# A change to a kernel

A Trainium2 kernel in raw Bass. Each change is traced through the code before it is run; then its result is given, and at the end why.

## The inputs

From the reference program:

~~~python
D_MODEL = 1024
BATCH = 1
SEQ = 1024
DEPTH = 1
RET_HEADS = 4
RET_DK = 128
RET_DV = 256
RET_CHUNK = 128
NSA_HEADS = 8
NSA_KV_GROUPS = 2
NSA_GROUP_HEADS = NSA_HEADS // NSA_KV_GROUPS
NSA_DK = 64
CMP_BLOCK = 32
CMP_STRIDE = 16
CMP_HIDDEN = 256
SEL_BLOCK = 64
SEL_TOPK = 8
WINDOW = 512
D_FF = 2816
CONV_W = 3
EPS = 1e-6
NEG = -1e30
FORCE = 1e9
IN_SIZES = (RET_HEADS * RET_DK, RET_HEADS * RET_DK, RET_HEADS * RET_DV, RET_HEADS * RET_DV,
            NSA_HEADS * NSA_DK,
            NSA_KV_GROUPS * NSA_DK, NSA_KV_GROUPS * NSA_DK, NSA_KV_GROUPS * NSA_DK,
            NSA_KV_GROUPS * NSA_DK, NSA_KV_GROUPS * NSA_DK, NSA_KV_GROUPS * NSA_DK,
            3 * NSA_HEADS, D_MODEL, D_MODEL)
N_IN = sum(IN_SIZES)
_first_inputs = first_inputs
_narrow_inputs = first_inputs
D_MIX = D_MODEL
D_RWKV = D_MIX // 2
D_S5 = D_MIX - D_RWKV
RWKV_HEAD = 64
N_RWKV_HEADS = D_RWKV // RWKV_HEAD
LORA_W = 64
LORA_A = 64
LORA_G = 128
S5_CH = 16
S5_STATE = 64
def setup_inputs(seed=0):
    out = dict(first_inputs(seed))
    for name, value in second_inputs(seed + 1).items():
        if name != "x":
            out[name + "_2"] = value
    return out
def setup_inputs(seed=0):
    import zlib
    import numpy as np
    out = dict(_drawn_inputs(seed))
    spreads = {}
    factors = {'cmp_b1_v': 3.581,
     'b_ada_2': 8.0,
     'rw_w2_2': 8.0,
     'rw_a0_2': 8.0,
     'rw_a2_2': 4.957,
     'rw_k_k_2': 23.07,
     'rw_k_a_2': 7.902,
     'rw_lnx_w_2': 32.166,
     'rw_lnx_b_2': 200.0,
     's5_a_re_2': 64.0,
     's5_a_im_2': 64.0,
     's5_log_dt_2': 64.0,
     's5_b_re_2': 64.0,
     's5_b_im_2': 64.0,
     's5_c_re_2': 64.0,
     's5_c_im_2': 64.0,
     's5_b_glu_2': 28.746,
     's5_gain_2': 24.631}
    for name, (base, spread) in spreads.items():
        noise = np.random.default_rng([zlib.crc32(name.encode()), seed]).standard_normal(out[name].shape)
        drawn = base * np.exp(spread * noise) if base else spread * noise
        out[name] = __import__('jax').numpy.asarray(drawn.astype(out[name].dtype))
    for name, factor in factors.items():
        out[name] = (out[name] * factor).astype(out[name].dtype)
    return out
~~~

## The kernel

This version passes the check below. Parts that the changes do not touch are left out, as marked.

~~~python
from contextlib import ExitStack, contextmanager
import numpy as np
import concourse.bass as bass
from concourse import mybir
P = 128
F32 = mybir.dt.float32
F32R = mybir.dt.float32r
ACT = mybir.ActivationFunctionType
ALU = mybir.AluOpType
AX = mybir.AxisListType.X
S = 1024
D = 1024
KD = D // P
NT = S // P
HALF = 512
NH = S // HALF
# ... lines 17 to 24 left out
NSA_H, NSA_G, NSA_D = 8, 2, 64
NC_PAD, N_CMP = 64, 63
CMP_LEN, CMP_STRIDE, CMP_HID = 32, 16, 256
N_BLK, SEL_K = 16, 8
# ... lines 29 to 39 left out
    def at(self, name, kib, shape, dtype=F32):
        return self.nc.alloc_sbuf_tensor_at(name, shape, dtype, offset=ARENA + int(kib * KB))
@contextmanager
def phase(nc, names, banks=()):
    with ExitStack() as ctx:
        sems = {n: nc.alloc_semaphore(name=f"{n}_{nc.next_id()}") for n in names.split()}
# ... lines 46 to 50 left out
class Steps:
    def __init__(self, eng, sem, base=0):
        self.eng, self.sem, self.base, self.n = eng, sem, base, 0
    def do(self, ins):
        self.n += 1
        ins.then_inc(self.sem, 1)
        return ins
    def wait(self):
        self.eng.wait_ge(self.sem, self.base + self.n)
    def link(self, ins):
        self.do(ins)
        self.wait()
def both(names):
    return " ".join(f"{n}{b}" for n in names.split() for b in range(2)) + " "
# ... lines 65 to 78 left out
def gemm(nc, mem, name, n_units, k_tiles, weight, rhs, epilogue, at, extra="", norm=None):
    raw = [mem.at(f"{name}_raw{b}", at + 4 * b, [P, KD, P]) for b in range(2)]
# ... lines 81 to 87 left out
    with phase(nc, names, banks) as (block, s, ps):
# ... lines 89 to 92 left out
        def _(sp):
            def load(p, b):
                sp.wait_ge(s[f"split_done{b}"], p)
                sp.dma_start(raw[b][:, 0:k_tiles, :], weight(2 * p + b)).then_inc(s[f"weight_loaded{b}"], 16)
            pairs(sp, n_units, load)
        @block.gpsimd
        def _(pool):
            def split(p, b):
                pool.wait_ge(s[f"weight_loaded{b}"], 16 * p + 16)
                pool.wait_ge(s[f"products_done{b}"], p)
                pool_high(nc, w_hi[b][:, 0:k_tiles, :], raw[b][:, 0:k_tiles, :], mem.one).then_inc(s[f"hi_done{b}"], 1)
                pool.wait_ge(s[f"hi_done{b}"], p + 1)
                nc.gpsimd.tensor_tensor(w_lo[b][:, 0:k_tiles, :], raw[b][:, 0:k_tiles, :], w_hi[b][:, 0:k_tiles, :],
                                        ALU.subtract).then_inc(s[f"split_done{b}"], 1)
            pairs(pool, n_units, split, norm.pool_part if norm else None)
        @block.tensor
        def _(pe):
            first = [True]
            def products(p, b):
                pe.wait_ge(s[f"split_done{b}"], p + 1)
                pe.wait_ge(s[f"acc_read{b}"], p)
                ready = (lambda k: norm.ready(pe, k)) if norm and first else None
                first.clear()
                three_pass(nc, acc[b], w_hi[b], w_lo[b], hi, lo, k_tiles, ready=ready).then_inc(s[f"products_done{b}"], 1)
            pairs(pe, n_units, products)
# ... lines 118 to 121 left out
    last = None
# ... lines 123 to 151 left out
    rows = [mem.at(f"prm_rows{r}", 112 + r, [P, P]) for r in range(PRM_ROWS)]
# ... lines 153 to 160 left out
        def _(sp):
            sp.dma_start(ident[:], ins["k_ident"]).then_inc(s["const_loaded"], 16)
            for i in range(NT):
                b = i % 2
                if i >= 2:
                    sp.wait_ge(s[f"turned{b}"], i // 2)
                sp.dma_start(xin[b][:], x[i]).then_inc(s[f"x_loaded{b}"], 16)
        @block.scalar
        def _(act):
            act.wait_ge(s["rows_zero"], PRM_ROWS)
            for name, n in VECTORS:
                r, at = divmod(PRM[name], P)
                act.dma_start(rows[r][at:at + n, :], flat(ins[name]).rearrange("(r p) -> r p", p=P)).then_inc(s["rows_loaded"], 16)
# ... lines 174 to 189 left out
        def _(dve):
            for r in range(PRM_ROWS):
                nc.vector.memset(rows[r][:], 0.0).then_inc(s["rows_zero"], 1)
            nc.vector.memset(env["ones"][:], 1.0)
            for i in range(NT):
                b = i % 2
                dve.wait_ge(s[f"turned{b}"], i // 2 + 1)
                nc.vector.tensor_copy(xT[:, :, i * P:(i + 1) * P], turn[b][:]).then_inc(s[f"copied{b}"], 1)
            dve.wait_ge(s["rows_turned"], 1)
            nc.vector.tensor_copy(prm[:, 0:PRM_ROWS * P], ps["rowsT"][:].rearrange("p r c -> p (r c)"))
RMS_SEMS = "squared0 squared1 summed total rstd_done norm_step hi_done lo_done mid_done modulated "
def rms_programs(nc, mem, env, block, s, tot, name, at, tails):
# ... lines 202 to 208 left out
    def _(act):
        for k in range(KD):
            b = k % 2
            if k >= 2:
                act.wait_ge(s["summed"], k - 1)
            nc.scalar.activation(sq[b][:], xT[:, k, :], ACT.Square).then_inc(s[f"squared{b}"], 1)
        act.wait_ge(s["norm_step"], 2)
        nc.scalar.activation(rstd[:], rstd[:], ACT.Sqrt).then_inc(s["rstd_done"], 1)
        if act_tail:
            act_tail(act)
    @block.vector
    def _(dve):
# ... lines 221 to 228 left out
        steps = Steps(dve, s["norm_step"])
# ... lines 230 to 234 left out
    def _(pe):
        pe.wait_ge(s["summed"], KD)
        for t in range(NH):
            last = nc.tensor.matmul(tot[:, t, :], ones[:], sums[:, t * HALF:(t + 1) * HALF], start=True, stop=True)
        last.then_inc(s["total"], 1)
        if pe_tail:
            pe_tail(pe)
class SplitNorm:
    def __init__(self, nc, mem, env, name, gain=None, scale=None, shift=None):
        self.nc, self.mem, self.env, self.name, self.gain, self.scale, self.shift = nc, mem, env, name, gain, scale, shift
# ... lines 245 to 269 left out
    def pool_part(self, pool):
        nc, hi, lo = self.nc, self.env["hi"], self.env["lo"]
        for k in range(KD):
            pool.wait_ge(self.s["hi_done"], k + 1)
            nc.gpsimd.tensor_tensor(lo[:, k, :], self.mid[k % 2][:], hi[:, k, :], ALU.subtract).then_inc(self.s["lo_done"], 1)
# ... lines 275 to 288 left out
    rows = [mem.at(f"{name}_rows{b}", 128 + 4 * b, [P, D]) for b in range(2)]
# ... lines 290 to 317 left out
        def _(sp):
            for i in range(NT):
                b = i % 2
                sp.wait_ge(s[f"rows_copied{b}"], i // 2 + 1)
                sp.dma_start(o[i], rows[b][:]).then_inc(s[f"row_stored{b}"], 16)
            for b in range(2):
                sp.wait_ge(s[f"row_stored{b}"], 16 * (NT // 2))
def store_epilogue(nc, mem, name, at, n_units, dst, step=1):
    stage = [mem.at(f"{name}_stage{b}", at + 4 * b, [P, S]) for b in range(2)]
    half = lambda b, h: stage[b][:].rearrange("p (j h m) -> p h m j", h=NH, j=step)[:, h]
    chunks = lambda b, h, acc: acc[b][:, h, :].rearrange("p (m j) -> p m j", j=step)
    def epilogue(block, s, acc, ps):
        @block.scalar
        def _(act):
            def copy(p, b):
                act.wait_ge(s[f"products_done{b}"], p + 1)
                act.wait_ge(s[f"stored{b}"], 16 * p)
                nc.scalar.activation(half(b, 0), chunks(b, 0, acc), ACT.Copy).then_inc(s[f"epilogue_a{b}"], 1)
                act.wait_ge(s[f"epilogue_a{b}"], p + 1)
                act.wait_ge(s[f"acc_read{b}"], p + 1)
                act.dma_start(dst[bass.ds((2 * p + b) * P, P), :], stage[b][:]).then_inc(s[f"stored{b}"], 16)
            pairs(act, n_units, copy)
            act.wait_ge(s["stored0"], 16 * ((n_units + 1) // 2))
            act.wait_ge(s["stored1"], 16 * (n_units // 2))
        @block.vector
        def _(dve):
            def copy(p, b):
                dve.wait_ge(s[f"products_done{b}"], p + 1)
                dve.wait_ge(s[f"stored{b}"], 16 * p)
                dve.wait_ge(s[f"epilogue_a{b}"], p + 1)
                nc.vector.tensor_copy(half(b, 1), chunks(b, 1, acc)).then_inc(s[f"acc_read{b}"], 1)
            pairs(dve, n_units, copy)
    return epilogue
def residual_gemm(nc, mem, env, name, weight, rhs, k_tiles, gate=None):
# ... lines 352 to 354 left out
        def _(dve):
            def add(p, b):
                dve.wait_ge(s[f"products_done{b}"], p + 1)
                u = 2 * p + b
                x = xT[:, bass.ds(u, 1), :].rearrange("p k (h t) -> p (k h) t", h=NH)
                if gate is None:
                    nc.vector.tensor_tensor(x, x, acc[b][:], ALU.add).then_inc(s[f"acc_read{b}"], 1)
                else:
                    nc.vector.scalar_tensor_tensor(out=x, in0=acc[b][:], scalar=prm[:, bass.ds(gate + u, 1)], in1=x,
                                                   op0=ALU.mult, op1=ALU.add).then_inc(s[f"acc_read{b}"], 1)
            pairs(dve, KD, add)
# ... lines 366 to 369 left out
def feed_forward(nc, mem, env, name, up, down, kind, norm, gate=None):
    xT, prm, hi, lo = env["xT"], env["prm"], env["hi"], env["lo"]
    C = FT // 2
    at = 104
    raw = [mem.at(f"{name}_raw{b}", at + 4 * b, [P, KD, P]) for b in range(2)]
# ... lines 375 to 388 left out
    with phase(nc, names, banks) as (block, s, ps):
# ... lines 390 to 406 left out
        def _(sp):
            def load_up(c, j):
                for i in range(2):
                    sp.wait_ge(s[f"up_split{i}"], 2 * c + j)
                    sp.dma_start(raw[i][:], up(i, 2 * c + j)).then_inc(s[f"up_loaded{i}"], 16)
            def load_down(d):
                sp.wait_ge(s["down_split"], d)
                sp.dma_start(d_raw[:], down(d)).then_inc(s["down_loaded"], 16)
            turns(sp, load_up, load_down)
        @block.gpsimd
        def _(pool):
            def split_up(c, j):
                for i in range(2):
                    pool.wait_ge(s[f"up_loaded{i}"], 32 * c + 16 * (j + 1))
                    pool.wait_ge(s[f"up_done{i}"], 2 * c + j)
                    pool_high(nc, w_hi[i][:], raw[i][:], mem.one).then_inc(s[f"up_hi{i}"], 1)
                    pool.wait_ge(s[f"up_hi{i}"], 2 * c + j + 1)
                    nc.gpsimd.tensor_tensor(w_lo[i][:], raw[i][:], w_hi[i][:], ALU.subtract).then_inc(s[f"up_split{i}"], 1)
            def split_down(d):
                pool.wait_ge(s["down_loaded"], 16 * d + 16)
                pool.wait_ge(s["chunk_done"], d)
                pool_high(nc, d_hi[:], d_raw[:], mem.one).then_inc(s["down_hi"], 1)
                pool.wait_ge(s["down_hi"], d + 1)
                nc.gpsimd.tensor_tensor(d_lo[:], d_raw[:], d_hi[:], ALU.subtract).then_inc(s["down_split"], 1)
            turns(pool, split_up, split_down, norm.pool_part)
        @block.tensor
        def _(pe):
            first = [True]
# ... lines 435 to 451 left out
        def _(dve):
            def hidden(c, j):
# ... lines 454 to 456 left out
                if kind == "conv":
                    steps = Steps(dve, s["vector_step"], f * 2)
# ... lines 459 to 471 left out
            def split_low(c, j):
                dve.wait_ge(s["g_hi_done"], 2 * c + j + 1)
                nc.vector.tensor_tensor(g_lo[:, j, :], prod[j][:], g_hi[:, j, :], ALU.subtract).then_inc(s["g_split"], 1)
# ... lines 475 to 517 left out
def retention(nc, mem, env, projT, ins):
# ... lines 519 to 533 left out
    on = [mem.at(f"ret_on{q}", 183 + q, [P, RET_DV]) for q in range(2)]
# ... lines 535 to 543 left out
    with phase(nc, names, banks) as (block, s, ps):
        turn, score, outp, y = ([ps[f"{n}0"], ps[f"{n}1"]] for n in ("turn", "score", "out", "y"))
        def heads(eng, body):
            pairs(eng, RET_H, body)
# ... lines 548 to 550 left out
        def _(sp):
            sp.dma_start(dmask[:], ins["k_dmask"].rearrange("h m c -> m h c")).then_inc(s["consts"], 16)
            sp.dma_start(xi[:], ins["k_xi"]).then_inc(s["consts"], 16)
            sp.dma_start(col[:], ins["k_retcol"]).then_inc(s["consts"], 16)
            def load(p, b):
                h = 2 * p + b
                sp.wait_ge(s[f"head_done{b}"], p)
                sp.dma_start(qT[b][:], projT[bass.ds((RQ + h) * P, P), :]).then_inc(s[f"head_loaded{b}"], 16)
                sp.dma_start(kT[b][:], projT[bass.ds((RK + h) * P, P), :]).then_inc(s[f"head_loaded{b}"], 16)
                sp.dma_start(vT[b][:], projT[bass.ds((RV + 2 * h) * P, 2 * P), :].rearrange("(e p) t -> p e t", p=P)).then_inc(s[f"head_loaded{b}"], 16)
                sp.dma_start(gT[b][:], projT[bass.ds((RG + 2 * h) * P, 2 * P), :].rearrange("(e p) t -> p e t", p=P)).then_inc(s[f"gates_loaded{b}"], 16)
            heads(sp, load)
# ... lines 563 to 628 left out
        def _(pool):
            pool.wait_ge(s["consts"], 48)
            def head(p, b):
                pool.wait_ge(s[f"head_loaded{b}"], 48 * p + 48)
                for n in range(NCH):
                    q, m = n % 2, use(p, b, n)
                    if n == 0:
                        pool.wait_ge(s["zeta_done"], 2 * p + b + 1)
                    pool.wait_ge(s[f"out_done{q}"], m)
                    nc.gpsimd.tensor_tensor(qx[q][:], qT[b][:, n * P:(n + 1) * P], xi_h[b][:], ALU.mult).then_inc(s[f"q_scaled{q}"], 1)
            heads(pool, head)
        @block.vector
        def _(dve):
# ... lines 642 to 647 left out
            def state(p, b, n):
# ... lines 649 to 652 left out
                steps = Steps(dve, s["vector_step"], (16 * p + 8 * b + n) * 3)
# ... lines 654 to 663 left out
            def normed(p, b, n):
# ... lines 665 to 668 left out
                nc.vector.tensor_scalar(on[q][:], outp[q][:, 0:RET_DV], st[:, 6:7], st[:, 10:11], ALU.subtract, ALU.mult).then_inc(s[f"normed{q}"], 1)
# ... lines 670 to 677 left out
            def head(p, b):
# ... lines 679 to 694 left out
                        gated(p, b, n - 2)
                normed(p, b, NCH - 1)
                gated(p, b, NCH - 2)
                gated(p, b, NCH - 1)
                dve.wait_ge(s["y_gated0"], use(p, b, NCH))
                dve.wait_ge(s["y_gated1"], use(p, b, NCH))
                nc.vector.tensor_scalar(hi[:, bass.ds(2 * h, 2), :], y32[b][:], 1.0, None, ALU.mult).then_inc(s[f"high_done{b}"], 1)
                dve.wait_ge(s[f"high_done{b}"], p + 1)
                nc.vector.tensor_tensor(lo[:, bass.ds(2 * h, 2), :], y32[b][:], hi[:, bass.ds(2 * h, 2), :], ALU.subtract).then_inc(s[f"head_done{b}"], 1)
            heads(dve, head)
def nsa_buffers(mem):
# ... lines 706 to 711 stand in the diff
        vc=mem.at("nsa_vc", 128.5, [P, NSA_G, NSA_D]),
        gates=mem.at("nsa_gates", 129, [P, NT, N_GATE]),
        slopes=mem.at("nsa_slopes", 130, [P, NSA_H]),
        o=mem.at("nsa_o", 56, [P, NT, NSA_H * NSA_D]),
        dist=mem.at("nsa_dist", 88, [P, 2 * S - P], F32R),
        dwin=mem.at("nsa_dwin", 95.5, [P, WINDOW + P], F32R),
        dcmp=mem.at("nsa_dcmp", 98, [P, NT, NC_PAD], F32R),
        cmask=mem.at("nsa_cmask", 100, [P, NT, NC_PAD]),
    )
def nsa_prepare(nc, mem, env, N, projT, ins):
    LP = CMP_LEN // 2
    prm, ident = env["prm"], env["ident"]
    scale = NSA_D ** -0.5
    w1 = [mem.at(f"cmp_w1{j}", 131 + 16 * j, [P, LP, CMP_HID]) for j in range(2)]
    src = [[mem.at(f"cmp_src{j}{g}", 163 + 8 * j + 4 * g, [P, S]) for g in range(NSA_G)] for j in range(2)]
    shifted = [mem.at(f"cmp_shift{i}", 195 + 4 * i, [P, NSA_G, NC_PAD, CMP_STRIDE // 2]) for i in range(2)]
    w2 = mem.at("cmp_w2", 203, [P, 2, 2, NSA_D])
    pos = mem.at("cmp_pos", 204, [LP, 2, P])
    posT = mem.at("cmp_posT", 205, [P, 2, LP])
    hid = mem.at("cmp_hid", 205.5, [P, 2, NSA_G, NC_PAD])
    kraw = mem.at("nsa_kraw", 40, [P, 2, NSA_G, S])
# ... lines 733 to 738 left out
    with phase(nc, names, banks) as (block, s, ps):
        @block.sync
        def _(sp):
            for j, name in enumerate(("cmp_w1_k", "cmp_w1_v")):
                sp.dma_start(w1[j][:], ins[name].rearrange("a (l p) n -> (a p) l n", p=P)).then_inc(s["w1a" if j == 0 else "w1b"], 16)
        @block.scalar
        def _(act):
            for j, name in enumerate(("cmp_pos_k", "cmp_pos_v")):
                act.dma_start(pos[:, j, :], ins[name].rearrange("a (l q) d -> (a l) (q d)", q=2)).then_inc(s["pos_in"], 16)
            for j, t in enumerate((KCR, VCR)):
                for g in range(NSA_G):
                    rows = projT[t * P + g * NSA_D:t * P + (g + 1) * NSA_D, :]
                    act.dma_start(src[j][g][0:NSA_D, :], rows).then_inc(s["src_in"], 16)
                    act.dma_start(src[j][g][NSA_D:P, 0:S - 1], rows[:, 1:S]).then_inc(s["src_in"], 16)
# ... lines 753 to 755 left out
            for j, t in enumerate((KS, KW)):
                for g in range(NSA_G):
                    act.dma_start(kraw[0:NSA_D, j, g, :], projT[t * P + g * NSA_D:t * P + (g + 1) * NSA_D, :]).then_inc(s["kv_in"], 16)
            act.dma_start(N["ksT"][NSA_D:NSA_D + N_BLK], ins["k_onehot"]).then_inc(s["tab_in"], 16)
            act.dma_start(N["slopes"][:], ins["k_slopes"]).then_inc(s["tab_in"], 16)
            act.dma_start(N["cmask"][:], ins["k_cmask"]).then_inc(s["tab_in"], 16)
            act.wait_ge(s["gate_in"], 16)
            nc.scalar.activation(tmp[0:N_GATE, :], tmp[0:N_GATE, :], ACT.Sigmoid).then_inc(s["gate_done"], 1)
            for j in range(2):
# ... lines 765 to 775 left out
                if j == 0:
                    nc.scalar.activation(N["kcT"][0:NSA_D], ps["out_ps"][0:NSA_D], ACT.Copy, scale=scale).then_inc(s["out_copied"], 1)
                else:
                    nc.scalar.activation(N["vc"][:], ps["out_ps"][:], ACT.Copy).then_inc(s["out_copied"], 1)
        @block.gpsimd
        def _(pool):
            for j, t in enumerate((VS, VW)):
                if j == 1:
                    pool.wait_ge(s["vrow_turned"], 2)
                pool.dma_start(vrow[:], projT[t * P:(t + 1) * P, :]).then_inc(s["vrow_in"], 16)
            for name, dst in (("k_dist", N["dist"]), ("k_dwin", N["dwin"]), ("k_dcmp", N["dcmp"])):
                pool.dma_start(dst[:], ins[name]).then_inc(s["table_done"], 16)
            pool.wait_ge(s["table_done"], 48)
        @block.tensor
        def _(pe):
# ... lines 791 to 798 left out
            for j in range(2):
                pe.wait_ge(s["vrow_in"], 16 * (j + 1))
                for half in range(2):
                    if 2 * j + half > 0:
                        pe.wait_ge(s["vrow_copied"], 2 * j + half)
# ... lines 804 to 807 left out
            for j in range(2):
# ... lines 809 to 813 left out
                for i in range(2):
                    for l in range(LP):
                        half, r = divmod(l, LP // 2)
# ... lines 817 to 834 left out
        def _(dve):
# ... lines 836 to 840 left out
            def shift(j):
                for half in range(2):
# ... lines 843 to 846 left out
                    last.then_inc(s[f"shift{half}"], 1)
            shift(0)
            dve.wait_ge(s["gate_turned"], 1)
            nc.vector.tensor_copy(N["gates"][:], ps["gate_ps"][:]).then_inc(s["gate_copied"], 1)
            for n in range(4):
                dve.wait_ge(s["vrow_turned"], n + 1)
                dst = (N["vs"], N["vw"])[n // 2]
                nc.vector.tensor_copy(dst[:, (n % 2) * 4:(n % 2) * 4 + 4, :], ps["vrow_ps"][:]).then_inc(s["vrow_copied"], 1)
            dve.wait_ge(s["kv_in"], 64)
            nc.vector.tensor_scalar(N["ksT"][0:NSA_D], kraw[0:NSA_D, 0], scale, None, ALU.mult)
            nc.vector.tensor_scalar(N["kwT"][0:NSA_D], kraw[0:NSA_D, 1], scale, None, ALU.mult)
            dve.wait_ge(s["tab_in"], 48)
            dve.wait_ge(s["hidden_done"], 1)
            shift(1)
def nsa_compressed(nc, mem, env, N, projT, selT, ins):
    ident = env["ident"]
    qc = [mem.at(f"cmpq{b}", 131 + 4 * b, [NSA_D, NSA_H, P]) for b in range(2)]
    slopeI = mem.at("cmp_slopeI", 139, [P, NSA_H, P], F32R)
    e = [mem.at(f"cmp_e{b}", 143 + 2 * b, [P, NSA_H, NC_PAD]) for b in range(2)]
    pT = [mem.at(f"cmp_pT{b}", 147 + 2 * b, [P, 4, P]) for b in range(2)]
    small = mem.at("cmp_small", 151, [P, 4, NSA_H])
    pg = mem.at("cmp_pg", 152, [P, NSA_G, NC_PAD + 4])
    imp = mem.at("cmp_imp", 153, [P, 4, NSA_G, N_BLK])
    above = mem.at("cmp_above", 154, [P, NSA_G, N_BLK, N_BLK])
    equal = mem.at("cmp_equal", 156, [P, NSA_G, N_BLK, N_BLK])
    before = mem.at("cmp_before", 158, [P, N_BLK, N_BLK])
    keep = mem.at("cmp_keep", 159, [P, NT, N_BLK])
# ... lines 874 to 883 stand in the diff
            sp.dma_start(keep[:], ins["k_keep"]).then_inc(s["tab_in"], 16)
            sp.dma_start(force[:], ins["k_force"]).then_inc(s["tab_in"], 16)
            def load(p, b):
                sp.wait_ge(s[f"scores_done{b}"], p)
                q = projT[NQ * P:(NQ + 4) * P, bass.ds((2 * p + b) * P, P)].rearrange("(h d) t -> d h t", d=NSA_D)
                sp.dma_start(qc[b][:], q).then_inc(s[f"q_in{b}"], 16)
            pairs(sp, NT, load)
        @block.tensor
        def _(pe):
            pe.wait_ge(s["slope_done"], 1)
            def scores(p, b):
                i = 2 * p + b
                pe.wait_ge(s[f"q_in{b}"], 16 * p + 16)
                pe.wait_ge(s[f"exp_in{b}"], p)
                for h in range(NSA_H):
                    out = ps[f"sc{b}"][:, h * NC_PAD:(h + 1) * NC_PAD]
                    nc.tensor.matmul(out, qc[b][:, h, :], N["kcT"][0:NSA_D, h // 4, :], start=True, stop=False)
                    last = nc.tensor.matmul(out, slopeI[:, h, :], N["dcmp"][:, bass.ds(i, 1), :].rearrange("p i c -> p (i c)"),
                                            start=False, stop=True)
                last.then_inc(s[f"scores_done{b}"], 1)
            def values(p, b):
# ... lines 905 to 910 left out
                pe.wait_ge(s["o_taken"], 2 * p + b)
# ... lines 912 to 915 left out
                last.then_inc(s[f"o_done{b}"], 1)
# ... lines 917 to 919 left out
                nc.tensor.transpose(ps["bt"][0:NSA_G * N_BLK, b, :], imp[:, 3].rearrange("p g j -> p (g j)"), ident[:]).then_inc(s[f"bias_turned{b}"], 1)
# ... lines 921 to 927 left out
        def _(act):
            def body(p, b):
                act.wait_ge(s[f"exp_in{b}"], p + 1)
                nc.scalar.activation(e[b][:], e[b][:], ACT.Exp).then_inc(s[f"exp_done{b}"], 1)
                act.wait_ge(s[f"turned{b}"], p + 1)
                act.wait_ge(s[f"o_done{b}"], p)
# ... lines 934 to 936 left out
                nc.scalar.activation(selrow[b][:], ps["bt"][0:NSA_G * N_BLK, b, :], ACT.Copy).then_inc(s[f"bias_copied{b}"], 1)
# ... lines 938 to 943 left out
        def _(dve):
            dve.wait_ge(s["tab_in"], 48)
            for h in range(NSA_H):
                last = nc.vector.tensor_scalar(slopeI[:, h, :], ident[:], N["slopes"][:, h:h + 1], None, ALU.mult)
            last.then_inc(s["slope_done"], 1)
            nc.vector.memset(pg[:], 0.0).then_inc(s["setup"], 1)
            dve.wait_ge(s["setup"], 1)
            wide = [P, NSA_H, NC_PAD]
            def body(p, b):
                i = 2 * p + b
                steps = Steps(dve, s["vector_step"], i * K)
                sc = ps[f"sc{b}"][:].rearrange("p (h c) -> p h c", c=NC_PAD)
                dve.wait_ge(s[f"scores_done{b}"], p + 1)
                steps.link(nc.vector.tensor_reduce(small[:, 0, :], sc, AX, ALU.max))
                dve.wait_ge(s[f"turned{b}"], p)
                nc.vector.tensor_tensor(e[b][:], sc, small[:, 0, :].unsqueeze(2).broadcast_to(wide), ALU.subtract).then_inc(s[f"exp_in{b}"], 1)
                dve.wait_ge(s[f"exp_done{b}"], p + 1)
# ... lines 961 to 968 left out
                steps.wait()
# ... lines 970 to 975 left out
                for g in range(NSA_G):
                    other = imp[:, 1, g].unsqueeze(1).broadcast_to([P, N_BLK, N_BLK])
                    own = imp[:, 1, g].unsqueeze(2).broadcast_to([P, N_BLK, N_BLK])
                    steps.do(nc.vector.tensor_tensor(above[:, g], other, own, ALU.is_gt))
                    steps.do(nc.vector.tensor_tensor(equal[:, g], other, own, ALU.is_equal))
                steps.wait()
                for g in range(NSA_G):
                    last = nc.vector.tensor_tensor(equal[:, g], equal[:, g], before[:], ALU.mult)
                steps.link(last)
                steps.link(nc.vector.tensor_tensor(above[:], above[:], equal[:], ALU.add))
                steps.link(nc.vector.tensor_reduce(imp[:, 2], above[:], AX, ALU.add))
                for o in range(2):
                    dve.wait_ge(s[f"bias_turned{o}"], p + (b if o == 0 else 0))
                nc.vector.tensor_scalar(imp[:, 3], imp[:, 2], float(SEL_K), NEG, ALU.is_ge, ALU.mult).then_inc(s[f"bias_done{b}"], 1)
                assert steps.n == K, steps.n
                dve.wait_ge(s[f"o_done{b}"], p + 1)
                gates = N["gates"][:, bass.ds(i, 1), 0:NSA_H].rearrange("p i (h o) -> p (i h) o", o=2)
                o = N["o"][:, bass.ds(i, 1), :].rearrange("p i (h o d) -> p (i h) o d", o=2, d=NSA_D)
                for odd in range(2):
                    last = nc.vector.tensor_tensor(o[:, :, odd, :], ps[f"odd{odd}"][:, 0:4 * NSA_D].rearrange("p (h d) -> p h d", d=NSA_D),
                                                   gates[:, :, odd:odd + 1].broadcast_to([P, 4, NSA_D]), ALU.mult)
                last.then_inc(s["o_taken"], 1)
            pairs(dve, NT, body)
def nsa_attend(nc, mem, env, N, projT, selT, ins):
# ... lines 1000 to 1010 stand in the diff
    tiles = lambda i, r: i + 1 - first(i, r)
    GROUPS, before = [], []
    for j, (i, r) in enumerate(JOBS):
        before.append(len(GROUPS))
        for g in range(-(-tiles(i, r) // 4)):
            GROUPS.append((j, 4 * g, min(4, tiles(i, r) - 4 * g)))
    NG = len(GROUPS)
    assert NG % 2 == 0
    with phase(nc, names, banks) as (block, s, ps):
        def heads(eng, body):
            for h in range(NSA_H):
                body(*divmod(h, 2))
        def use(p, b, j):
            return 2 * NT * p + NT * b + j // 2
        def scored(p, b, j):
            if j == len(JOBS) - 1:
                return s[f"head_scored{b}"], p + 1
            if j % 2:
                return s["scores_done1"], 2 * (NT - 1) * p + (NT - 1) * b + j // 2 + 1
            return s["scores_done0"], use(p, b, j) + 1
        def group_use(p, b, n):
            return NG * p + (NG // 2) * b + n // 2
        @block.sync
# ... lines 1034 to 1063 stand in the diff
                pe.wait_ge(s[f"diag_done{r}"], use(p, b, j) + 1)
                for n in range(before[j], NG if j + 1 == len(JOBS) else before[j + 1]):
                    _, t0, nt = GROUPS[n]
                    pe.wait_ge(s[f"group_copied{n % 2}"], group_use(p, b, n))
                    for t in range(nt):
                        last = nc.tensor.matmul(ps[f"pt{n % 2}"][:, t * P:(t + 1) * P], prob[r][:, (t0 + t) * P:(t0 + t + 1) * P], diag[r][:],
                                                start=True, stop=True)
                    last.then_inc(s[f"grouped{n % 2}"], 1)
            def values(p, b, j):
                i, r = JOBS[j]
                for n in range(before[j], NG if j + 1 == len(JOBS) else before[j + 1]):
                    pe.wait_ge(s[f"group_copied{n % 2}"], group_use(p, b, n) + 1)
                h, out = 2 * p + b, ps[f"ob{i % 2}"][b * NSA_D:(b + 1) * NSA_D, 0:P]
                if r == 0:
                    pe.wait_ge(s[f"o_read{i % 2}"], h * (NT // 2) + i // 2)
                    nc.tensor.matmul(out, N["o"][:, i, h * NSA_D:(h + 1) * NSA_D], ident[:], start=True, stop=False)
                v = N["vs"] if r == 0 else N["vw"]
                cols = slice(p // 2 * NSA_D, (p // 2 + 1) * NSA_D)
                for t in range(tiles(i, r)):
                    last = nc.tensor.matmul(out, v[:, first(i, r) + t, cols], probT[r][:, t, :],
                                            start=False, stop=(r == 1 and t == tiles(i, r) - 1))
                last.then_inc(s[f"o_done{r}"], 1)
# ... lines 1086 to 1095 left out
        def copy_group(eng, p, b, n, op):
            j, t0, nt = GROUPS[n]
            i, r = JOBS[j]
            eng.wait_ge(s[f"grouped{n % 2}"], group_use(p, b, n) + 1)
            if j >= 2:
                eng.wait_ge(s[f"o_done{r}"], use(p, b, j))
            dst = probT[r][:, t0:t0 + nt, :].rearrange("p t c -> p (t c)")
            op(dst, ps[f"pt{n % 2}"][:, 0:nt * P]).then_inc(s[f"group_copied{n % 2}"], 1)
# ... lines 1104 to 1106 left out
        def _(act):
            def exps(p, b, j):
                i, r = JOBS[j]
                act.wait_ge(s[f"max_done{r}"], use(p, b, j) + 1)
                if j >= 2:
                    n = before[j - 1] - 1
                    act.wait_ge(s[f"grouped{n % 2}"], group_use(p, b, n) + 1)
                else:
                    for parity in range(2):
                        act.wait_ge(s[f"grouped{parity}"], group_use(p, b, 0))
                n = tiles(i, r) * P
                nc.scalar.activation(prob[r][:, 0:n], ps[f"sc{r}"][:, 0:n], ACT.Exp, bias=small[r][:, 0:1],
                                     accum_out=small[r][:, 1:2]).then_inc(s[f"exp_done{r}"], 1)
# ... lines 1120 to 1128 left out
        def _(dve):
            def maxima(p, b, j):
# ... lines 1131 to 1133 left out
                dve.wait_ge(s[f"exp_done{r}"], m)
                nc.vector.tensor_reduce(small[r][:, 0:1], ps[f"sc{r}"][:, 0:tiles(i, r) * P], AX, ALU.max, negate=True).then_inc(s[f"max_done{r}"], 1)
            steps = Steps(dve, s["vector_step"])
            def weight(p, b, j):
                i, r = JOBS[j]
                dve.wait_ge(s[f"exp_done{r}"], use(p, b, j) + 1)
# ... lines 1140 to 1142 left out
                nc.vector.tensor_scalar(diag[r][:], ident[:], small[r][:, 3:4], None, ALU.mult).then_inc(s[f"diag_done{r}"], 1)
            def output(p, b, j):
# ... lines 1145 to 1151 left out
                nc.vector.tensor_tensor(lo[rows, p, c], out, hi[rows, p, c], ALU.subtract).then_inc(s[f"o_read{i % 2}"], 1)
            def head(p, b):
                nc.vector.tensor_scalar(slopeI[b][:], ident[:], N["slopes"][:, bass.ds(2 * p + b, 1)], None, ALU.mult).then_inc(s[f"slope_done{b}"], 1)
# ... lines 1155 to 1165 left out
def gated_epilogue(nc, mem, name, gate, store=None, other=None, split=None):
# ... lines 1167 to 1171 left out
    def epilogue(block, s, acc, ps):
# ... lines 1173 to 1190 left out
        def _(dve):
            def body(p, b):
# ... lines 1193 to 1198 left out
                if store is None:
# ... lines 1200 to 1207 left out
                    nc.vector.tensor_tensor(tile(m_lo), st[b][:], tile(m_hi), ALU.subtract).then_inc(s["vector_step"], 1)
                    dve.wait_ge(s["vector_step"], u + 1)
            pairs(dve, KD, body)
    return epilogue
def shift_epilogue(nc, mem, env, name, at, n_units, dst, mu):
# ... lines 1213 to 1215 left out
    def epilogue(block, s, acc, ps):
        @block.scalar
        def _(act):
            def body(p, b):
                act.wait_ge(s[f"products_done{b}"], p + 1)
                act.wait_ge(s[f"epilogue_b{b}"], p)
                nc.scalar.activation(st[b][:].rearrange("p (h t) -> p h t", h=NH), acc[b][:], ACT.Copy).then_inc(s[f"acc_read{b}"], 1)
                act.wait_ge(s[f"epilogue_b{b}"], p + 1)
                act.dma_start(dst[bass.ds((2 * p + b) * P, P), :], df[b][:]).then_inc(s[f"stored{b}"], 16)
            pairs(act, n_units, body)
            act.wait_ge(s["stored0"], 16 * ((n_units + 1) // 2))
            act.wait_ge(s["stored1"], 16 * (n_units // 2))
        @block.vector
        def _(dve):
            def body(p, b):
                u = 2 * p + b
                steps = Steps(dve, s["vector_step"], u * 2)
# ... lines 1233 to 1236 left out
                steps.wait()
# ... lines 1238 to 1241 left out
def modulation(nc, mem, env, ins):
    prm = env["prm"]
    W, NB = 4 * P, 6
    raw = [mem.at(f"ada_raw{b}", 104 + 16 * b, [P, KD, W]) for b in range(NB)]
# ... lines 1246 to 1250 left out
    with phase(nc, names, [(f"ada{b}", [P, W // P], F32) for b in range(2)]) as (block, s, ps):
        def load(eng, parity):
            for u in range(parity, n, 2):
                if u >= NB:
                    eng.wait_ge(s[f"part_done{u % 2}"], (u - NB) // 2 + 1)
                eng.dma_start(raw[u % NB][:], w[:, :, u * W:(u + 1) * W]).then_inc(s[f"w_in{u % NB}"], 16)
        @block.sync
        def _(sp):
            load(sp, 0)
        @block.scalar
        def _(act):
            nc.scalar.activation(c_act[:], prm[:, PRM["c_2"]:PRM["c_2"] + KD], ACT.Silu).then_inc(s["c_done"], 1)
            load(act, 1)
        @block.tensor
        def _(pe):
            for u in range(n):
                b = u % 2
                pe.wait_ge(s[f"part_done{b}"], u // 2 + 1)
                if u >= 2:
                    pe.wait_ge(s[f"read{b}"], u // 2)
                for j in range(W // P):
                    last = nc.tensor.matmul(ps[f"ada{b}"][:, j:j + 1], part[b][:, j * P:(j + 1) * P], env["ones"][:, 0:1], start=True, stop=True)
                last.then_inc(s[f"done{b}"], 1)
        @block.vector
        def _(dve):
            st = Steps(dve, s["vector_step"])
# ... lines 1277 to 1308 left out
def rwkv(nc, mem, env, zT, ins):
    prm, ident, hi, lo = env["prm"], env["ident"], env["hi"], env["lo"]
    at = iter(range(104, 208, 4))
# ... lines 1312 to 1347 left out
    with phase(nc, names, banks) as (block, s, ps):
        A, B, C, Dd = ps["A"], ps["B"], ps["C"], ps["D"]
        flat2 = lambda x: x[:].rearrange("p h t -> p (h t)")
        two = lambda x: x[:].rearrange("p (h t) -> p h t", h=NH)
# ... lines 1352 to 1572 left out
        def _(dve):
            dve.wait_ge(s["const_in"], 96)
            nc.vector.memset(GT[:], 0.0).then_inc(s["setup"], 1)
            dve.wait_ge(s["setup"], 1)
            K = VSTEPS
            def body(f, wait):
                st = Steps(dve, s["vector_step"], f * K)
# ... lines 1580 to 1596 left out
                tt(ch(e3), ch(cs)[:, :, L - 1:L].broadcast_to([P, S // L, L]), ch(cs), ALU.subtract).then_inc(s["scanned"], 1)
# ... lines 1598 to 1621 left out
                for n2 in range(2):
                    for g in range(2):
# ... lines 1624 to 1630 left out
                        tt(QT[g][:], QT[g][:], ident[:].unsqueeze(1).broadcast_to([P, 4, P]), ALU.add).then_inc(s["m1_read"], 1)
# ... lines 1632 to 1696 left out
                tt(tile(lo), y[:], tile(hi), ALU.subtract).then_inc(s["turn_done"], 1)
# ... lines 1698 to 1713 left out
def s5_setup(nc, mem, env, B5, uperm, ins):
    ident = env["ident"]
    vin, wc, toep, pw, u8 = (B5[n] for n in ("vin", "wc", "toep", "pw", "u8"))
    rows = mem.at("s5_rows", 200, [GP, 3, P])
# ... lines 1718 to 1735 left out
    with phase(nc, names, banks) as (block, s, ps):
        @block.sync
        def _(sp):
# ... lines 1739 to 1742 left out
            for i, name in enumerate(("s5_c_re_2", "s5_c_im_2")):
                cv = ins[name].rearrange("a (b g) c p -> (a g c) b p", b=4)
                for half in range(2):
                    sp.dma_start(crow[:, i, :, half * S5_P:(half + 1) * S5_P], cv).then_inc(s["params_in"], 16)
# ... lines 1747 to 1758 left out
        def _(pool):
            nc.gpsimd.memset(toep[:], 0.0).then_inc(s["toep_zero"], 1)
# ... lines 1761 to 1805 left out
        def _(dve):
# ... lines 1807 to 1816 left out
            for ri in range(2):
                for o in range(2):
                    half = slice(o * S5_P, (o + 1) * S5_P)
# ... lines 1820 to 2024 left out
def s5_gate(nc, mem, env, yperm, ins, cat):
# ... lines 2026 to 2033 left out
        def _(sp):
            for k in range(4):
                b = k % 2
                if k >= 2:
                    sp.wait_ge(s["gelu_done"], k - 1)
                sp.dma_start(yin[b][:], yperm[k * P:(k + 1) * P]).then_inc(s[f"y_in{b}"], 16)
        @block.scalar
        def _(act):
            for k in range(4):
                b = k % 2
                act.wait_ge(s[f"y_in{b}"], 16 * (k // 2 + 1))
                nc.scalar.activation(zz[:, k, :].rearrange("p (m j) -> p m j", j=STEP), yin[b][:].rearrange("p j m -> p m j"),
                                     ACT.Gelu_apprx_tanh).then_inc(s["gelu_done"], 1)
                act.wait_ge(s["gelu_done"], k + 1)
                nc.scalar.activation(z_hi[:, k, :], zz[:, k, :], ACT.Copy).then_inc(s["high_done"], 1)
        @block.vector
        def _(dve):
            for k in range(4):
                dve.wait_ge(s["high_done"], k + 1)
                nc.vector.tensor_tensor(z_lo[:, k, :], zz[:, k, :], z_hi[:, k, :], ALU.subtract)
# ... lines 2054 to 2056 left out
        def _(act):
            for u in range(4):
                p, b = divmod(u, 2)
                act.wait_ge(s[f"products_done{b}"], p + 1)
                act.wait_ge(s[f"epilogue_b{b}"], p)
                c = PRM["s5_b_glu_2"] + u
                nc.scalar.activation(gout[b][:].rearrange("p (h t) -> p h t", h=NH), acc[b][:], ACT.Sigmoid, bias=prm[:, c:c + 1])\
                    .then_inc(s[f"acc_read{b}"], 1)
        @block.vector
        def _(dve):
            for u in range(4):
                p, b = divmod(u, 2)
                dve.wait_ge(s[f"acc_read{b}"], p + 1)
                nc.vector.tensor_tensor(zz[:, u, :], zz[:, u, :], gout[b][:], ALU.mult).then_inc(s[f"epilogue_b{b}"], 1)
# ... lines 2071 to 2074 left out
    with phase(nc, "step summed total inverse root scaled high", [("tot", [P, NH, HALF], F32)]) as (block, s, ps):
        @block.vector
        def _(dve):
# ... lines 2078 to 2089 left out
            for k in range(4):
# ... lines 2091 to 2093 left out
                dve.wait_ge(s["high"], k + 1)
                nc.vector.tensor_tensor(lo[:, 4 + k, :], zz[:, k, :], hi[:, 4 + k, :], ALU.subtract)
        @block.tensor
        def _(pe):
            pe.wait_ge(s["summed"], 1)
            for h in range(NH):
                last = nc.tensor.matmul(ps["tot"][:, h, :], ones[:], sums[:, h * HALF:(h + 1) * HALF], start=True, stop=True)
            last.then_inc(s["total"], 1)
        @block.scalar
        def _(act):
            act.wait_ge(s["inverse"], 1)
            nc.scalar.activation(rs[:], rs[:], ACT.Sqrt).then_inc(s["root"], 1)
            for k in range(4):
                act.wait_ge(s["scaled"], k + 1)
                nc.scalar.activation(hi[:, 4 + k, :], zz[:, k, :], ACT.Copy).then_inc(s["high"], 1)
# ... lines 2109 to 2113 left out
def constants():
# ... lines 2115 to 2138 left out
    blk = np.arange(NC_PAD)[None, None, :]
# ... lines 2140 to 2155 left out
    same = i // 64 == t // 64
# ... lines 2157 to 2163 left out
def build(nc, ins, out):
    mem = Memory(nc)
# ... lines 2166 to 2173 left out
    mem.one = env["ones"][:, 0:1]
# ... lines 2175 to 2192 left out
    N = nsa_buffers(mem)
# ... lines 2194 to 2201 left out
    rows = lambda w: (lambda c: w.rearrange("a (c j p) n -> c (a p) j n", p=P, j=2)[bass.ds(c, 1)].rearrange("c p j n -> (c p) j n"))
# ... lines 2203 to 2231 left out
~~~

## The check

Each version is built for the chip and then run in the instruction-level simulator with its race detector on. The run must end, and the outputs must be finite and agree with the reference within bounds. A version can fail by a data race, a semaphore race, a deadlock, NaN or inf, wrong values, a read of memory that it has not written, or a refusal by the build. The simulator fills memory that was never written with NaN and refuses most reads of bytes that still belong to an earlier tile. The race detector takes semaphore waits and drains, with what follows from them, as order. Queue order serves between TensorE's matmuls and transposes, except in the row-tile case below; on another engine it does not order a compute instruction's write after an earlier compute instruction's read, whatever the distance. It also counts as data races, when nothing orders them, two engines on one PSUM bank and 32-partition quadrant, reads included; two matmuls from different row tiles of one tiling mode into one bank and quadrant; and two Pool instructions in which different Q7 cores both read or both write the same 16 partitions, the cores being counted from each operand's start partition. A wait on an engine's compute instruction covers its earlier compute instructions. Most reads of SBUF or PSUM bytes last written under another tensor's name are refused, padding included.

## Change 1, to the kernel above

~~~diff
--- before.py
+++ after.py
@@ -706,6 +706,9 @@
     return dict(
         ksT=mem.at("nsa_ksT", 104, [P, NSA_G, S]),
         kwT=mem.at("nsa_kwT", 112, [P, NSA_G, S]),
+        ks_both=mem.at("nsa_ks_both", 164, [P, NSA_G, S], F32R),
+        kw_both=mem.at("nsa_kw_both", 172, [P, NSA_G, S], F32R),
+        ks_blk=mem.at("nsa_ks_blk", 180, [P, NSA_G, S], F32R),
         vs=mem.at("nsa_vs", 120, [P, NT, P]),
         vw=mem.at("nsa_vw", 124, [P, NT, P]),
         kcT=mem.at("nsa_kcT", 128, [P, NSA_G, NC_PAD]),
@@ -874,10 +877,22 @@
     force = mem.at("cmp_force", 159.5, [P, NT, N_BLK])
     selrow = [mem.at(f"cmp_selrow{b}", 160 + b * 0.5, [NSA_G * N_BLK, P]) for b in range(2)]
     names = both("q_in scores_done exp_in exp_done p_done turned p_copied o_done bias_done bias_turned bias_copied bias_stored") \
-        + "o_taken tab_in slope_done vector_step setup"
+        + "o_taken tab_in slope_done vector_step setup keys_high"
     banks = [(f"{n}{b}", [P, HALF], F32) for n in ("sc", "pt", "odd") for b in range(2)] + [("bt", [P, 2, P], F32)]
     K = 17
     with phase(nc, names, banks) as (block, s, ps):
+        @block.gpsimd
+        def _(pool):
+            low, raw = slice(0, NSA_D), (N["ksT"], N["kwT"])
+            rows = NSA_D + N_BLK
+            for g in range(NSA_G):
+                for j, both_parts in enumerate((N["ks_both"], N["kw_both"])):
+                    nc.gpsimd.tensor_tensor(both_parts[low, g], raw[j][low, g], mem.one[low].broadcast_to([NSA_D, S]), ALU.mult)
+                nc.gpsimd.tensor_tensor(N["ks_blk"][0:rows, g], N["ksT"][0:rows, g], mem.one[0:rows].broadcast_to([rows, S]), ALU.mult)\
+                    .then_inc(s["keys_high"], 1)
+                pool.wait_ge(s["keys_high"], g + 1)
+                for j, both_parts in enumerate((N["ks_both"], N["kw_both"])):
+                    nc.gpsimd.tensor_tensor(both_parts[NSA_D:P, g], raw[j][low, g], both_parts[low, g], ALU.subtract)
         @block.sync
         def _(sp):
             sp.dma_start(before[:], ins["k_before"]).then_inc(s["tab_in"], 16)
@@ -1000,11 +1015,13 @@
     ident, hi, lo = env["ident"], env["hi"], env["lo"]
     diag = [mem.at(f"att_diag{r}", 158 + 0.5 * r, [P, P]) for r in range(2)]
     qh = [mem.at(f"att_q{b}", 131 + 4 * b, [P, S]) for b in range(2)]
+    q_high = [mem.at(f"att_q_high{b}", 188 + 4 * b, [P, S], F32R) for b in range(2)]
+    q_low = [mem.at(f"att_q_low{b}", 196 + 4 * b, [P, S], F32R) for b in range(2)]
     slopeI = [mem.at(f"att_slopeI{b}", 139 + 0.5 * b, [P, P], F32R) for b in range(2)]
     prob = [mem.at("att_prob0", 140, [P, S]), mem.at("att_prob1", 144, [P, S])]
     probT = [mem.at("att_probT0", 148, [P, NT, P]), mem.at("att_probT1", 152, [P, NT, P])]
     small = [mem.at(f"att_small{r}", 156 + r, [P, 4]) for r in range(2)]
-    names = both("q_in head_scored slope_done scores_done max_done exp_done grouped group_copied diag_done o_done o_read") + "vector_step"
+    names = both("q_in q_high_done q_split head_scored slope_done scores_done max_done exp_done grouped group_copied diag_done o_done o_read") + "vector_step"
     banks = [(f"sc{r}", [P, S], F32) for r in range(2)] + [(f"{n}{r}", [P, HALF], F32) for n in ("pt", "ob") for r in range(2)]
     JOBS = [(i, r) for i in range(NT) for r in range(2)]
     first = lambda i, r: 0 if r == 0 else max(0, i - WINDOW // P)
@@ -1034,30 +1051,44 @@
         def _(sp):
             def load(p, b):
                 h = 2 * p + b
-                sp.wait_ge(s[f"head_scored{b}"], p)
+                sp.wait_ge(s[f"q_split{b}"], p)
                 sp.dma_start(qh[b][0:NSA_D], projT[bass.ds(h * NSA_D + NQ * P, NSA_D), :]).then_inc(s[f"q_in{b}"], 16)
                 sp.dma_start(qh[b][NSA_D:NSA_D + N_BLK], selT[bass.ds(p // 2 * N_BLK, N_BLK), :]).then_inc(s[f"q_in{b}"], 16)
             heads(sp, load)
+        @block.gpsimd
+        def _(pool):
+            def split(p, b):
+                pool.wait_ge(s[f"q_in{b}"], 32 * p + 32)
+                pool.wait_ge(s[f"head_scored{b}"], p)
+                low, blk = slice(0, NSA_D), slice(NSA_D, NSA_D + N_BLK)
+                for half in (slice(0, NSA_D), slice(NSA_D, P)):
+                    last = nc.gpsimd.tensor_tensor(q_high[b][half], qh[b][low], mem.one[low].broadcast_to([NSA_D, S]), ALU.mult)
+                last.then_inc(s[f"q_high_done{b}"], 1)
+                nc.gpsimd.tensor_tensor(q_low[b][blk], qh[b][blk], mem.one[blk].broadcast_to([N_BLK, S]), ALU.mult)
+                pool.wait_ge(s[f"q_high_done{b}"], p + 1)
+                nc.gpsimd.tensor_tensor(q_low[b][low], qh[b][low], q_high[b][low], ALU.subtract).then_inc(s[f"q_split{b}"], 1)
+            heads(pool, split)
         @block.tensor
         def _(pe):
             def scores(p, b, j):
                 i, r = JOBS[j]
                 m = use(p, b, j)
                 if j == 0:
-                    pe.wait_ge(s[f"q_in{b}"], 32 * p + 32)
+                    pe.wait_ge(s[f"q_split{b}"], p + 1)
                     pe.wait_ge(s[f"slope_done{b}"], p + 1)
                 pe.wait_ge(s[f"exp_done{r}"], m)
                 n = tiles(i, r) * P
                 rows = NSA_D + N_BLK if r == 0 else NSA_D
-                keys = N["ksT"] if r == 0 else N["kwT"]
+                both_parts, high = (N["ks_both"], N["ks_blk"]) if r == 0 else (N["kw_both"], N["kw_both"])
                 table = N["dist"] if r == 0 else N["dwin"]
                 off = (NT - 1 - i) * P if r == 0 else WINDOW + P - n
                 for c in range(0, n, HALF):
                     w = min(HALF, n - c)
                     out = ps[f"sc{r}"][:, c:c + w]
-                    k = keys[0:rows, bass.ds(p // 2, 1), first(i, r) * P + c:first(i, r) * P + c + w].rearrange("p g s -> p (g s)")
+                    k = slice(first(i, r) * P + c, first(i, r) * P + c + w)
                     nc.tensor.matmul(out, slopeI[b][:], table[:, off + c:off + c + w], start=True, stop=False)
-                    last = nc.tensor.matmul(out, qh[b][0:rows, i * P:(i + 1) * P], k, start=False, stop=True)
+                    nc.tensor.matmul(out, q_high[b][:, i * P:(i + 1) * P], both_parts[:, p // 2, k], start=False, stop=False)
+                    last = nc.tensor.matmul(out, q_low[b][0:rows, i * P:(i + 1) * P], high[0:rows, p // 2, k], start=False, stop=True)
                 last.then_inc(scored(p, b, j)[0], 1)
             def turns(p, b, j):
                 i, r = JOBS[j]
~~~

### Trace

1. The diff, hunk by hunk.
- `nsa_buffers`: new F32R tensors `ks_both` (164 KiB), `kw_both` (172), `ks_blk` (180), each `[P, NSA_G, S]`, 8 KiB a partition.
- `nsa_compressed`: semaphore `keys_high`; a new Pool block fills the three tensors from `ksT` and `kwT`.
- `nsa_attend`: `q_high[b]` at 188 and 192, `q_low[b]` at 196 and 200, 4 KiB each; semaphores `q_high_done`, `q_split`.
- `nsa_attend`: the load waits on `q_split{b}` instead of `head_scored{b}`; a new Pool block `split`; the PE waits on `q_split{b}` and issues three matmuls a chunk.

2. Do the new tensors overlap live ones? `ks_both` 164–172, `kw_both` 172–180, `ks_blk` 180–188, `q_high` 188–196, `q_low` 196–204. In `nsa_compressed` the highest local is `selrow[1]`, 160.5–161; in `nsa_attend` it is `diag[1]`, 158.5–159. `src` (163–195), `shifted` (195–203) and `w2` (203) share the range, but they belong to `nsa_prepare`, an earlier phase, and the new names are written before they are read. The top, 204, lies under `hid` at 205.5. No clash.

3. The new Pool block of `nsa_compressed`, g = 0, in issue order, with start partition and count:
- I1: write `ks_both[0:64, 0]`, read `ksT[0:64, 0]`, `mem.one[0:64]`.
- I2: write `kw_both[0:64, 0]`, read `kwT[0:64, 0]`, `mem.one[0:64]`.
- I3: write `ks_blk[0:80, 0]`, read `ksT[0:80, 0]`, `mem.one[0:80]`; `keys_high` becomes 1.
- `pool.wait_ge(s["keys_high"], g + 1)`, value 1.
- I4: write `ks_both[64:128, 0]`, read `ksT[0:64, 0]`, `ks_both[0:64, 0]`.
- I5: the same for `kw_both`.

Are the sources written? `ksT[0:64]` and `kwT[0:64]` come from the DVE in `nsa_prepare`, and `ksT[64:80]` from the `k_onehot` DMA, which the DVE covers with `tab_in` 48. The body of `phase`, which orders one phase after another, is left out. Is the read of `both_parts[low, g]` in I4 ordered after I1? The wait on I3 covers its earlier ones, so it is.

4. Do different Q7 cores meet on the same 16 partitions here? Cores are counted from each operand's start partition. I1 to I3 start every operand at 0, so core k handles 16k to 16k+15 throughout. I4 and I5 read from 0 and write from 64: core 0 writes 64–79, core 3 writes 112–127. I4 and I5 write different tensors. For g = 1, I1' and I2' follow without a wait and write `both_parts[0:64, 1]`, partitions disjoint from 64–127. I3' writes `ks_blk[0:80, 1]`, where core 4 writes partitions 64–79, while core 0 wrote partitions 64–79 of `ks_both` and `kw_both` in I4 and I5 with no wait between. The bytes and tensors differ. Whether the detector counts partitions alone is not stated, so this stays a possible race, not a certain one. `keys_high` runs 1, 2 against waits 1, 2 with a single producer.

5. The Pool block `split`, head 0 (p = 0, b = 0). Waits: `q_in0` ≥ 32, after two DMAs of 16; `head_scored0` ≥ 0. Then:
- J1: write `q_high[0][0:64]`, read `qh[0][0:64]`, `mem.one[0:64]`.
- J2: write `q_high[0][64:128]`, read the same two; `q_high_done0` becomes 1.
- J3: `q_low[b][blk]` written from `qh[b][blk]` and `mem.one[blk]`, all starting at 64, 16 partitions.
- `pool.wait_ge(s[f"q_high_done{b}"], p + 1)`.
- J4: write `q_low[0][0:64]`, read `qh[0][0:64]`, `q_high[0][0:64]`; `q_split0` becomes 1.

J1 and J2 read with the same cores and write disjoint partitions. J4 reads J1's output after the wait on J2. J3 reads `mem.one[64:80]` with core 0, counted from start 64; J1 and J2 read only `mem.one[0:64]`, so inside this block that slice has one core. J2 and J3 both write partitions 64–79 with core 0. J3 and J4 touch disjoint partitions. For the next head the `mem.one[0:64]` and `mem.one[64:80]` reads keep the same cores. The earlier read of `mem.one[64:80]` by core 4, in I3, lies in the previous phase. No cross-core pair appears in this block.

6. Semaphore counts. `q_in{b}`: the load of head (p, b) waits `q_split{b}` ≥ p, incremented by J4 of (p−1, b), which followed the wait for 32p. So only two DMAs are in flight on it, and 32p + 32 means both landed: 32, 64, 96, 128. J4 covers J1 to J3, so `qh[b]` is free to overwrite. Is `q_high[b]` rewritten under the PE? For p = 1 Pool waits `head_scored{b}` ≥ 1, set by the last matmul of job 15 of (0, b); the Trainium skill, "PSUM — Partial Sum Buffer", states that matmuls complete in program order. For p = 3 the wait is 3 and the PE waits `q_split` ≥ 4. Cycle? Pool (p, b) needs the PE on (p−1, b), which needs Pool's work only up to (p−1, b). The chain runs backwards and ends at p = 0. The write of `slopeI[b]` keeps its waits in lines left out.

7. Matmul operands. Job (0, 0): n = 128, k = 0:128; stationary `q_high[b][:, 0:128]` with 128 rows against `ks_both[:, g, k]` with 128 rows; then `q_low[0:80]` against `ks_blk[0:80]`. Job (7, 0): n = 1024, two chunks of 512. Job (7, 1): first = 3, n = 640, k = 384:896 and 896:1024, rows = 64. All start at partition 0, as the removed 80- and 64-row matmuls did, so the row tile position is unchanged. `q_low[80:128]` is never written and never read. `p // 2` is a Python integer, since `heads` uses `range`. All pairs are F32R with F32R.

8. The arithmetic. The second matmul gives qhi·khi + qhi·klo; the third gives qlo·khi plus selection bias × one-hot for r = 0. Only qlo·klo is dropped. The bias is 0 or about −1e30 after rounding, finite, and masks as before.

9. Are I4, I5 and J2 legal, inputs at partition 0 and output at 64? The Trainium skill, "GPSIMD Engine Reference", says core k owns partitions 16k to 16k+15 for ordinary compute, which raises doubt about a shifted output. The compiler check under "VectorE: DVE Perf Modes" compares the SBUF inputs only, and those start together in every new instruction. The check's wording, cores counted from each operand's start partition, treats differing starts as a case it simulates. Pool writing F32R appears in `pool_high` targets only through lines left out. A refusal remains possible but is not shown.

10. Weighing. No fault is certain on the printed lines. Counts close, every read has a writer under its name, and the sums are right. Two doubts remain: the cross-core pair of step 4 (I4 and I5 against I3', different tensors on partitions 64–79), and the shifted Pool outputs of step 9. The riskiest access on shared bytes is I4 reading `both_parts[low, g]`, closed by `pool.wait_ge(s["keys_high"], g + 1)`. The forecast is a narrow pass, with a Pool data race next and a build refusal after it.

Verdict before the run: it passes the check (chance of passing: 57 in 100).

### Result

The version failed with a data race.

~~~text
RaceCondition: Serialization hazard (Pool instruction with Q7 core 0 writing SBUF partitions 64-79 then Pool instruction with Q7 core 4 writing SBUF partitions 64-79): the earlier instruction is Pool instruction #173 and engine Pool is only synchronized with Pool instructions through #171 when the current instruction issues; two Q7 cores both reading, or both writing, the same 16 SBUF partitions at the same time can corrupt data and hang the Pool engine (seen on trn2 hardware). Make the Pool engine wait for the earlier instruction's completion before it issues the current one.
Earlier instruction:
I-3860 :  PL TensorTensor out=[dt.float32r@nsa_kw_both_3436_set+131072:[[2048, 64], [1, 1024]]] in=[dt.float32@nsa_kwT_3434_set:[[2048, 64], [1, 1024]], dt.float32r@nsa_kw_both_3436_set:[[2048, 64], [1, 1024]]] op=AluOpType.subtract 
Current instruction:
I-3863 :  PL TensorTensor out=[dt.float32r@nsa_ks_blk_3437_set+1024:[[2048, 80], [1, 1024]]] in=[dt.float32@nsa_ksT_3433_set+1024:[[2048, 80], [1, 1024]], dt.float32@ones_52_set:[[128, 80], [0, 1024]]] op=AluOpType.mult  update:S[keys_high_3844]++1
~~~

## Trying a fix

Step 4 found this pair: #173 is I5 at g = 0, core 0 writing `kw_both` partitions 64-79; the current instruction is I3' at g = 1, core 4 writing `ks_blk`. Pool is synchronized only through #171, I3. A repair must make Pool wait for I5 before I3'.

~~~diff
--- before.py
+++ after.py
@@ -891,7 +891,9 @@
                 nc.gpsimd.tensor_tensor(N["ks_blk"][0:rows, g], N["ksT"][0:rows, g], mem.one[0:rows].broadcast_to([rows, S]), ALU.mult)\
                     .then_inc(s["keys_high"], 1)
-                pool.wait_ge(s["keys_high"], g + 1)
+                pool.wait_ge(s["keys_high"], 2 * g + 1)
                 for j, both_parts in enumerate((N["ks_both"], N["kw_both"])):
-                    nc.gpsimd.tensor_tensor(both_parts[NSA_D:P, g], raw[j][low, g], both_parts[low, g], ALU.subtract)
+                    last = nc.gpsimd.tensor_tensor(both_parts[NSA_D:P, g], raw[j][low, g], both_parts[low, g], ALU.subtract)
+                last.then_inc(s["keys_high"], 1)
+                pool.wait_ge(s["keys_high"], 2 * g + 2)
         @block.sync
         def _(sp):
~~~

`keys_high` now counts 1, 2, 3, 4, and Pool waits for each value in turn. The wait for 2 covers both subtractions of g = 0 before `ks_blk` is written for g = 1. Each producer precedes its wait, so no deadlock arises. The attention split uses core 0 for partitions 64-79 in J2 and J3 alike. The remaining risk is a fault that this error hid, such as phase ordering or rounding, in lines left out. Chance of passing: 85 in 100.

The patched version passed the check.

The pass confirms that ordering I5 before I3' clears the pair, though it was not run on a chip. It cures the fault and keeps the whole change. It gives up the overlap of I1' and I2' with the subtractions, and the wait for 4 orders nothing later in this block. "A repair must make Pool wait for I5" is too strong: issuing both `ks_blk` writes before the subtractions, behind one wait, would also remove the pair.

## Why change 1 failed

The rule comes from the check: two Q7 cores may not both write, or both read, the same 16 partitions unordered, whichever tensors they touch. Before the change the printed lines of `nsa_compressed` held no Pool compute instruction, so none of them needed the wait.

The message reports corruption and hangs on trn2. The Trainium skill, "GPSIMD Engine Reference", agrees that consecutive Pool instructions are no barrier between cores. This kernel was not run on a chip.

The trace in hindsight. Step 4 had the pair and then let it go: "Whether the detector counts partitions alone is not stated, so this stays a possible race". It is stated. The check counts "different Q7 cores both read or both write the same 16 partitions" and sets no condition on bytes or tensors. The cores and the missing wait were already on the page, so the failure was certain.

Step 10 inherited this as "No fault is certain on the printed lines" and forecast a narrow pass.

Step 9's doubt, outputs at 64 with inputs at 0, was no fault for the check: the patched version keeps `both_parts[NSA_D:P, g]`. That pass settles nothing about the chip. The fixed map on which step 9 rested that doubt, core k on partitions 16k to 16k+15, is false for an operand that starts elsewhere than 0: the cores are counted from each operand's start partition.

Step 2 miscounted `src`: the last one starts at 163 + 8 + 4 = 175 and ends at 179, not 195. Its finding of no clash stands.

To carry over. When a change adds Pool instructions whose operands start at different partitions, list the core that reads and the core that writes each 16 partitions, counted from each operand's start, across the loop boundary too. Two cores writing (or reading) one block with no wait or drain to order them fail this check even when the tensors differ.
